# A change to a kernel

A Trainium2 kernel in Tile. Each change is traced through the code before it is run; then its result is given, and at the end why.

## The inputs

From the reference program:

~~~python
D_MODEL = 1024
BATCH = 1
SEQ = 1024
DEPTH = 1
SSD_EXPAND = 2
SSD_D_INNER = SSD_EXPAND * D_MODEL
SSD_HEAD_DIM = 64
SSD_N_HEADS = SSD_D_INNER // SSD_HEAD_DIM
SSD_N_GROUPS = 4
SSD_HEADS_PER_GROUP = SSD_N_HEADS // SSD_N_GROUPS
SSD_D_STATE = 128
SSD_CONV_WIDTH = 4
SSD_CHUNK = 128
SSD_CONV_DIM = SSD_D_INNER + 2 * SSD_N_GROUPS * SSD_D_STATE
DT_MIN = 1e-3
DT_MAX = 1e-1
SC_WIDTH = D_MODEL
SC_CONV_WIDTH = 3
N_BRANCHES = 2
D_FF = 2816
FFN_CONV_WIDTH = 3
EPS = 1e-6
IN_SPLIT_SIZES = (SSD_D_INNER, SSD_CONV_DIM, SSD_N_HEADS,
                  SC_WIDTH, SC_WIDTH, SC_WIDTH, N_BRANCHES * D_MODEL)
D_IN_PROJ = sum(IN_SPLIT_SIZES)
kernel_name = "hybrid_ssd_shortconv_adaln_block"
_drawn_inputs = setup_inputs
def setup_inputs(seed: int = 0) -> dict:
    key = jax.random.key(seed)
    ks = jax.random.split(key, 32)
    f32 = jnp.float32
    def dense(k, fan_in, fan_out, scale=1.0):
        return jax.random.normal(k, (DEPTH, fan_in, fan_out), f32) * (scale * fan_in ** -0.5)
    def gain(k, n):
        return 1.0 + 0.05 * jax.random.normal(k, (DEPTH, n), f32)
    def small(k, shape, s=0.02):
        return s * jax.random.normal(k, shape, f32)
    u = jax.random.uniform(ks[8], (DEPTH, SSD_N_HEADS), f32)
    dt0 = jnp.exp(u * (np.log(DT_MAX) - np.log(DT_MIN)) + np.log(DT_MIN))
    dt_bias = dt0 + jnp.log(-jnp.expm1(-dt0))
    a_log = jnp.log(jax.random.uniform(ks[9], (DEPTH, SSD_N_HEADS), f32, 1.0, 16.0))
    return {
        "x": jax.random.normal(ks[0], (BATCH, SEQ, D_MODEL), f32),
        "c": jax.random.normal(ks[1], (BATCH, D_MODEL), f32),
        "ada_w": dense(ks[2], D_MODEL, 6 * D_MODEL, 0.5),
        "ada_b": small(ks[3], (DEPTH, 6 * D_MODEL)),
        "mix_pre_g": gain(ks[4], D_MODEL),
        "mix_post_g": gain(ks[5], D_MODEL),
        "w_in": dense(ks[6], D_MODEL, D_IN_PROJ),
        "ssd_conv_w": jax.random.normal(ks[7], (DEPTH, SSD_CONV_WIDTH, SSD_CONV_DIM), f32) * SSD_CONV_WIDTH ** -0.5,
        "ssd_conv_b": small(ks[10], (DEPTH, SSD_CONV_DIM)),
        "ssd_dt_bias": dt_bias,
        "ssd_a_log": a_log,
        "ssd_d": 1.0 + 0.1 * jax.random.normal(ks[11], (DEPTH, SSD_N_HEADS), f32),
        "ssd_norm_g": gain(ks[12], SSD_D_INNER),
        "w_ssd_out": dense(ks[13], SSD_D_INNER, D_MODEL),
        "sc_conv_w": jax.random.normal(ks[14], (DEPTH, SC_CONV_WIDTH, SC_WIDTH), f32) * SC_CONV_WIDTH ** -0.5,
        "w_sc_out": dense(ks[15], SC_WIDTH, D_MODEL),
        "w_o": dense(ks[16], D_MODEL, D_MODEL),
        "ffn_pre_g": gain(ks[17], D_MODEL),
        "ffn_post_g": gain(ks[18], D_MODEL),
        "w_up": dense(ks[19], D_MODEL, 2 * D_FF),
        "ffn_conv_w": jax.random.normal(ks[20], (DEPTH, FFN_CONV_WIDTH, 2 * D_FF), f32) * FFN_CONV_WIDTH ** -0.5,
        "ffn_conv_b": small(ks[21], (DEPTH, 2 * D_FF)),
        "w_down": dense(ks[22], D_FF, D_MODEL),
    }
def setup_inputs(seed=0):
    import zlib
    import numpy as np
    out = dict(_drawn_inputs(seed))
    spreads = {}
    factors = {'mix_post_g': 3.4,
     'ssd_conv_b': 8.0,
     'ssd_d': 4.643,
     'ssd_norm_g': 6.223,
     'ffn_pre_g': 2.99,
     'ffn_post_g': 3.975,
     'ffn_conv_b': 7.261}
    for name, (base, spread) in spreads.items():
        noise = np.random.default_rng([zlib.crc32(name.encode()), seed]).standard_normal(out[name].shape)
        drawn = base * np.exp(spread * noise) if base else spread * noise
        out[name] = __import__('jax').numpy.asarray(drawn.astype(out[name].dtype))
    for name, factor in factors.items():
        out[name] = (out[name] * factor).astype(out[name].dtype)
    return out
~~~

## The kernel

This version passes the check below. Parts that the changes do not touch are left out, as marked.

~~~python
from contextlib import ExitStack
import concourse.bass as bass
import concourse.tile as tile
from concourse import mybir
from concourse.masks import make_identity
from concourse._compat import with_exitstack
F32 = mybir.dt.float32
F32R = mybir.dt.float32r
BF16 = mybir.dt.bfloat16
AF = mybir.ActivationFunctionType
ALU = mybir.AluOpType
P = 128
T = 1024
D = 1024
KT = D // P
NG = 4
NCH = 8
DFF = 2816
KF = DFF // P
EPS = 1e-6
# ... lines 21 to 27 left out
def hybrid_kernel(ctx: ExitStack, tc: tile.TileContext, x, pack, ada_w, w_in,
                  w_ssd, w_sc, w_o, w_up, w_down, out):
    nc = tc.nc
    V, S, G, PE, SY = nc.vector, nc.scalar, nc.gpsimd, nc.tensor, nc.sync
    const = ctx.enter_context(tc.tile_pool(name="const", bufs=1))
    rawp = ctx.enter_context(tc.tile_pool(name="rawp", bufs=4))
# ... lines 34 to 36 left out
    small = ctx.enter_context(tc.tile_pool(name="small", bufs=4))
    dram = ctx.enter_context(tc.tile_pool(name="dram", bufs=1, space=bass.MemoryType.DRAM))
    class Scope:
        def __init__(self):
            self.es = ExitStack()
        def pool(self, name, bufs, **kw):
            return self.es.enter_context(tc.tile_pool(name=name, bufs=bufs, **kw))
        def psum(self, name, bufs):
            return self.pool(name, bufs, space=bass.MemoryType.PSUM)
        def close(self):
            self.es.close()
    cur = {}
    def evt(name):
        return ev.tile([P, T], F32, tag="ev", name=name)
    def qt(name):
        return qp.tile([P, 512], F32, tag="q", name=name)
    def bank(name):
        return cur["sp"].tile([P, 512], F32, tag="sp", name=name)
    def double(name):
        return cur["pm"].tile([P, 2, 512], F32, tag="mm", name=name)
    def kept(ins):
        return tc.keep_in_program_order(ins)
    npack = sum(n for _, n in PACK)
    pk = const.tile([P, npack], F32, name="pk")
# ... lines 61 to 63 left out
    for nm, n in PACK:
        cv[nm] = pk[:, off:off + n]
        off += n
    ident = const.tile([P, P], F32, name="ident")
    make_identity(nc, ident)
    ones = const.tile([P, P], F32, name="ones")
# ... lines 70 to 75 stand in the diff
    ysc_d = [dram.tile([P, T], F32, name=f"ysc_d{i}") for i in range(KT)]
    gate_d = [dram.tile([P, T], F32, name=f"gate_d{i}") for i in range(16)]
    f_d = [dram.tile([P, T], F32, name=f"f_d{i}") for i in range(KF)]
    x1_d = [dram.tile([P, D], F32, name=f"x1_d{i}") for i in range(NCH)]
    g_d = dram.tile([P, D], F32, name="g_d")
# ... lines 81 to 91 stand in the diff
        SY.dma_start(raw, src)
        return raw
    def split(src, hi, lo):
        S.copy(hi, src)
        V.tensor_sub(lo, src, hi.bitcast(F32))
    def load_split(src, name):
        raw = load_raw(src, name)
        hi = cur["wp"].tile([P, T], F32R, tag="hi", name=name + "_hi")
        lo = cur["wp"].tile([P, T], F32R, tag="lo", name=name + "_lo")
        split(raw, hi, lo)
        return [(hi[:, k * P:(k + 1) * P], lo[:, k * P:(k + 1) * P]) for k in range(8)]
    def small_split(src, name):
        hi = cur["ws"].tile([P, 512], F32R, tag="whi", name=name + "_hi")
        lo = cur["ws"].tile([P, 512], F32R, tag="wlo", name=name + "_lo")
        split(src, hi, lo)
        return [(hi[:, k * P:(k + 1) * P], lo[:, k * P:(k + 1) * P]) for k in range(4)]
    def gemm_into(ps, A, W):
        n = len(A)
        for k in range(n):
            wh, wl = W[k]
            for th in range(2):
                ah, al = A[k][th]
                PE.matmul(ps[th], wh, ah, start=(k == 0), stop=False)
                PE.matmul(ps[th], wh, al, start=False, stop=False)
            for th in range(2):
                PE.matmul(ps[th], wl, A[k][th][0], start=False, stop=(k == n - 1))
    def gemm(A, W, name):
        ps = cur["pm"].tile([P, 2, 512], F32, tag="mm", name=name)
        gemm_into([ps[:, 0, :], ps[:, 1, :]], A, W)
        return ps.rearrange("p a b -> p (a b)")
    def product(ps, A, W, first):
        for k in range(4):
            wh, wl = W[k]
            ah, al = A[k]
            skip = not first
            PE.matmul(ps, wh, ah, start=(first and k == 0), stop=False, skip_group_check=skip)
# ... lines 128 to 200 stand in the diff
        return pool.tile([P, 512], F32R, tag="sx", name=name)
    def split_act(src, name, pool=None):
        d = (new_act(name + "h", pool), new_act(name + "l", pool))
        split(src, *d)
        return d
# ... lines 206 to 211 stand in the diff
                pc = load_raw(ada_w[k * P:(k + 1) * P, i * D:(i + 1) * D], f"{name}_p{k}")
            for h in range(2):
                if early:
                    src = cur["ws"].tile([P, 512], F32, tag="whi", name=f"{name}_p{k}_{h}")
                    SY.dma_start(src, ada_w[k * P:(k + 1) * P, i * D + h * 512:i * D + h * 512 + 512])
                else:
                    src = pc[:, h * 512:h * 512 + 512]
                if k == 0:
# ... lines 220 to 234 stand in the diff
            r = v
        return r
    def plus_one(r, g):
# ... lines 238 to 247 stand in the diff
            d = qt(f"{name}_d{hf}")
            for j in range(4):
                V.tensor_scalar(d[:, j * P:(j + 1) * P], ident, r[:, hf * 4 + j:hf * 4 + j + 1], None, op0=ALU.mult)
            ds.append(d)
        yield
        ps = double(f"{name}_bc")
        for hf in range(2):
            PE.matmul(ps[:, hf, :], ones, ds[hf], start=True, stop=True)
            sl = slice(hf * 512, hf * 512 + 512)
            if dst is not None:
                S.copy(dst[:, sl], ps[:, hf, :])
            else:
                e = qt(f"{name}_e{hf}")
                S.copy(e, ps[:, hf, :])
# ... lines 262 to 282 stand in the diff
            if engines[k % len(engines)] == "A":
                S.activation(t, ps, AF.Identity, scale=s[:, k:k + 1], bias=b[:, k:k + 1])
            else:
                V.tensor_scalar(t, ps, s[:, k:k + 1], b[:, k:k + 1], op0=ALU.mult, op1=ALU.add)
            yield t
    def build_lower(ts, A, name, alloc, plain=None):
        keep = {"21": [], "s1": []}
        for k, t in enumerate(ts):
            if k < 4:
                keep["21"].append(t)
                if plain is not None:
                    SY.dma_start(a21_d[k], t)
                    plain.append(split_act(t, f"{name}21_{k}", cur["sx"]))
            else:
                A["22"].append(split_act(t, f"{name}22_{k}"))
                u = alloc(f"{name}_ks1_{k}")
                G.tensor_tensor(u, t, keep["21"][k - 4], op=ALU.add)
                keep["s1"].append(u)
        return keep
    def split_s1(A, keep, name):
        A["s1"] = [split_act(t, f"{name}s1_{k}") for k, t in enumerate(keep["s1"])]
    def build_upper(ts, A, keep, name):
        s2, s3, s4 = [], [], []
        for k, t in enumerate(ts):
            if k < 4:
                A["11"].append(split_act(t, f"{name}11_{k}"))
                s2.append(cur["sx"].tile([P, 512], F32, tag="sx", name=f"{name}_s2_{k}"))
                G.tensor_tensor(s2[k], keep["s1"][k], t, op=ALU.subtract)
                s3.append(qt(f"{name}_s3_{k}"))
                V.tensor_sub(s3[k], t, keep["21"][k])
            else:
                A["12"].append(split_act(t, f"{name}12_{k}"))
                V.tensor_sub(t, t, s2[k - 4])
                s4.append(t)
        return s2, s3, s4
    def finish_upper(A, sums, name):
        s2, s3, s4 = sums
        A["s2"] = [split_act(t, f"{name}s2_{k}", None if k < 2 else cur["sx"]) for k, t in enumerate(s2)]
        A["s4"] = [split_act(t, f"{name}s4_{k}", cur["sx"]) for k, t in enumerate(s4)]
        A["s3"] = [split_act(t, f"{name}s3_{k}", cur["sx"]) for k, t in enumerate(s3)]
    def operands():
        return {n: [] for n in ("11", "12", "22", "s1", "s2", "s3", "s4")}
    def pair_scope():
# ... lines 326 to 334 stand in the diff
        xs = []
        for j in range(4):
            i = th * 4 + j
            src = x[i * P:(i + 1) * P, :]
            if th:
                xt = evt(f"x{i}")
# ... lines 341 to 347 stand in the diff
    xs1 = load_x(1)
    s1 = plus_one(ada_chan(1, "sc1", True), "mix_pre_g")
    xs0 = load_x(0)
    sh1 = ada_chan(0, "sh1", True)
    def sxt(name):
        return cur["sx"].tile([P, 512], F32, tag="sx", name=name)
    A1 = operands()
    a21 = []
    keep = build_lower(channels(xs1, 1, s1, sh1, "h", lambda k, n: sxt(n) if k < 4 else qt(n)), A1, "h", sxt, a21)
    split_s1(A1, keep, "h")
    sums = build_upper(channels(xs0, 0, s1, sh1, "h"), A1, keep, "h")
    finish_upper(A1, sums, "h")
# ... lines 360 to 366 stand in the diff
            S.activation(dtv[:, th * 512:th * 512 + 512], pss[th], AF.Identity, bias=cv["dt_bias"])
    def dt_phase():
        nega = const.tile([P, 1], F32, name="nega")
        S.activation(nega, cv["a_log"], AF.Exp)
        V.tensor_scalar(nega, nega, -1.0, None, op0=ALU.mult)
        for th in range(2):
            v = dtv[:, th * 512:th * 512 + 512]
            e = qt(f"dt_e{th}")
            V.scalar_tensor_tensor(e, v, -1.0, v, op0=ALU.mult, op1=ALU.min)
            S.activation(e, e, AF.Exp)
            u = qt(f"dt_u{th}")
            V.tensor_scalar(u, e, 1.0, None, op0=ALU.add)
            l = qt(f"dt_l{th}")
            S.activation(l, u, AF.Ln)
            V.tensor_scalar(v, v, 0.0, None, op0=ALU.max)
            V.tensor_add(v, v, l)
            V.scalar_tensor_tensor(e, u, -1.0, e, op0=ALU.add, op1=ALU.subtract)
# ... lines 384 to 386 left out
            a = qt(f"dt_a{th}")
            V.tensor_scalar(a, v, nega, None, op0=ALU.mult)
            cs = qt(f"dt_cs{th}")
            for c in range(4):
                sl = slice(c * P, (c + 1) * P)
                V.tensor_tensor_scan(cs[:, sl], ones, a[:, sl], 0.0, op0=ALU.mult, op1=ALU.add)
            SY.dma_start(acs_d[th * 4:th * 4 + 4].rearrange("c h l -> h c l"),
                         cs[0:32, :].rearrange("h (c l) -> h c l", c=4))
            st = qt(f"dt_st{th}")
            V.tensor_copy(st[0:32, :], cs[0:32, :])
            V.tensor_copy(st[32:64, :], v[32:64, :])
            S.copy(st[64:96, :], cs[64:96, :])
            for c in range(4):
                sl = slice(c * P, (c + 1) * P)
                S.activation(st[96:128, sl], cs[96:128, sl], AF.Exp, scale=-1.0,
                             bias=cs[96:128, c * P + P - 1:c * P + P])
# ... lines 403 to 416 stand in the diff
            w = cv["ssd_w"][:, t * 4:t * 4 + 4]
            v = evt(f"xv{t}")
            S.activation(v, u, AF.Identity, scale=w[:, 3:4], bias=cv["ssd_b"][:, t:t + 1])
            for k in (2, 1, 0):
                s = 3 - k
                V.scalar_tensor_tensor(v[:, s:], u[:, :T - s], w[:, k:k + 1], v[:, s:], op0=ALU.mult, op1=ALU.add)
# ... lines 423 to 429 stand in the diff
    for g in range(NG):
        for j in range(0, 6, 2):
            xbc_pair(g, j)
        if g == 0:
            sts = list(dt_phase())
        for j in range(0, 4, 2):
            z_pair(g, j)
        if g == 1:
# ... lines 438 to 443 stand in the diff
    cur["pm"] = pss.psum("pm", 2)
    cur["sp"] = pss.psum("sp", 4)
    for k in range(4):
        t = qt(f"a21r{k}")
        SY.dma_start(t, a21_d[k])
        a21[k] = split_act(t, f"a21b_{k}")
    A1p = [(A1["11"][k], a21[k]) for k in range(4)] + [(A1["12"][k], A1["22"][k]) for k in range(4)]
    ph = Scope()
    ld = ph.pool("ld", 2)
    sw = ph.pool("sw", 1)
    mask = sw.tile([P, P], F32, name="mask")
    G.memset(mask, 1.0)
    G.affine_select(out=mask, in_=mask, pattern=[[1, P]], base=0, channel_multiplier=-1,
                    compare_op=ALU.is_ge, fill=0.0)
    def bc(ap, n):
        return ap.unsqueeze(2).to_broadcast([P, ap.shape[1], n])
    pend = []
    late = []
    def ssd_norm():
# ... lines 463 to 469 stand in the diff
    def ssd_late():
        rs, pn, y2, yo, g, c = late.pop(0)
        kept(PE.matmul(pn[:, 0:P], ones, rs, start=True, stop=True))
        V.tensor_tensor(y2, y2, pn[:, 0:P].unsqueeze(1).to_broadcast([P, 4, P]), op=ALU.mult)
        if c % 2 == 1:
            SY.dma_start(y_d[g][:, :, (c - 1) * P:(c + 1) * P], yo)
    def ssd_group(g):
        state = None
        xb = zt = yo = None
        for c in range(NCH):
            nm = f"{g}_{c}"
            if c % 2 == 0:
                tsl = slice(c * P, c * P + 256)
                xb = ld.tile([P, 6, 256], F32, tag="xb", name=f"xb{nm}")
                SY.dma_start(xb, xbc_d[g][:, :, tsl])
                zt = ld.tile([P, 4, 256], F32, tag="zt", name=f"zt{nm}")
                SY.dma_start(zt, z_d[g][:, :, tsl])
                yo = ld.tile([P, 4, 256], F32, tag="yo", name=f"yo{nm}")
            cs = slice((c % 2) * P, (c % 2) * P + P)
            hs = slice(g * 8, g * 8 + 8)
            E = ld.tile([P, 8, P], F32, tag="E", name=f"E{nm}")
            SY.dma_start(E.rearrange("p h l -> p (h l)"),
                         acs_d[c, hs, :].rearrange("h l -> (h l)").partition_broadcast(P))
            if c > 0:
                Cs = sw.tile([P, 8, P], F32, tag="Cs", name=f"Cs{nm}", bufs=2)
                S.activation(Cs, E, AF.Exp)
                V.tensor_tensor(Cs, Cs, xb[:, 5, cs].unsqueeze(1).to_broadcast([P, 8, P]), op=ALU.mult)
            if c < NCH - 1 and c > 0:
                cd = small.tile([P, 8], F32, tag="cd", name=f"cd{nm}")
                S.activation(cd, E[:, :, P - 1], AF.Exp)
# ... lines 500 to 519 left out
            V.tensor_tensor(E, E, sm.unsqueeze(1).to_broadcast([P, 8, P]), op=ALU.mult)
            yield
            pt = bank(f"y{nm}")
            for j in range(4):
                def ymm(o, lhs, rhs, first, last):
                    return PE.matmul(pt[o * 64:o * 64 + 64, j * P:j * P + P], lhs[:, 2 * j + o, :], rhs[:, 2 * j + o, :],
                                     start=first, stop=last)
                for o in range(2):
                    ins = ymm(o, xdt, E, True, c == 0)
                if c > 0:
                    for o in range(2):
                        ins = ymm(o, state, Cs, False, True)
            tc.keep_in_program_order(ins)
            if c < NCH - 1:
                pst = bank(f"st{nm}")
                PE.matmul(pst, Bt, xw.rearrange("p h d -> p (h d)"), start=True, stop=True)
                pst = pst.rearrange("p (h d) -> p h d", h=8)
                ns = sw.tile([P, 8, 64], F32, tag="state", name=f"state{nm}", bufs=2)
                if c > 0:
                    G.tensor_tensor(ns, state, bc(cd, 64), op=ALU.mult)
                    V.tensor_tensor(ns, pst, ns, op=ALU.add)
                else:
                    S.copy(ns, pst)
                state = ns
            if late:
                ssd_late()
            if pend:
                ssd_norm()
            y2 = yo[:, :, cs]
            for i in range(4):
                V.scalar_tensor_tensor(yo[:, i, cs], xb[:, i, cs], cv["ssd_d"][:, g * 4 + i:g * 4 + i + 1],
# ... lines 551 to 557 stand in the diff
    def sc_tile(i):
        W = load_split(w_in[41 + i * 3], f"wsc{i}")
        pc = gemm(A1p, W, f"scc{i}")
        ct = evt(f"sct{i}")
        S.copy(ct, pc)
        yield
        W = load_split(w_in[41 + i * 3 + 1], f"wsh{i}")
        ph = gemm(A1p, W, f"sch{i}")
        V.tensor_tensor(ct, ph, ct, op=ALU.mult)
        w = cv["sc_w"][:, i * 3:i * 3 + 3]
        u = evt(f"scu{i}")
        S.activation(u, ct, AF.Copy, scale=w[:, 2:3])
        for k in (1, 0):
            s = 2 - k
            V.scalar_tensor_tensor(u[:, s:], ct[:, :T - s], w[:, k:k + 1], u[:, s:], op0=ALU.mult, op1=ALU.add)
        yield
        W = load_split(w_in[41 + i * 3 + 2], f"wsb{i}")
        pb = gemm(A1p, W, f"scb{i}")
        V.tensor_tensor(u, pb, u, op=ALU.mult)
        SY.dma_start(ysc_d[i], u)
        yield
    def gate_tile(i):
        W = load_split(w_in[65 + i], f"wg{i}")
        ps = gemm(A1p, W, f"gps{i}")
        u = evt(f"gu{i}")
        S.activation(u, ps, AF.Tanh, scale=0.5)
        SY.dma_start(gate_d[i], u)
        yield
    def projections():
        for i in range(8):
            yield from sc_tile(i)
# ... lines 589 to 593 left out
        for _ in ssd_group(g):
# ... lines 595 to 601 left out
    for _ in proj:
# ... lines 603 to 605 left out
    pss = Scope()
    cur["pm"] = pss.psum("pm4", 4)
    cur["sp"] = None
    ph = Scope()
    gp = ph.pool("gp", 1)
    b2 = ph.pool("b2", 27)
    G1 = gp.tile([P, D], F32, name="G1")
    def slot(pool, name):
        if pool is act:
            return act.tile([P, 512], F32R, tag="act", name=name)
        return pool.tile([P, 512], F32R, tag="b2", name=name)
    def reload_split(src, g, pool, name):
        t = qt(name + "_r")
        SY.dma_start(t, src)
        d = (slot(pool, name + "h"), slot(pool, name + "l"))
        if g is None:
            split(t, *d)
        else:
            S.activation(d[0], t, AF.Copy, scale=g)
            V.scalar_tensor_tensor(d[1], t, g, d[0].bitcast(F32), op0=ALU.mult, op1=ALU.subtract)
        return d
    def mm3(ps, A, W, k, n):
        (ah, al), (wh, wl) = A, W
        PE.matmul(ps, wh, ah, start=(k == 0), stop=False)
        PE.matmul(ps, wh, al, start=False, stop=False)
        return PE.matmul(ps, wl, ah, start=False, stop=(k == n - 1))
    def branch_loads(th):
        tsl = slice(th * 512, th * 512 + 512)
        Ay = [reload_split(y_d[k // 4][:, k % 4, tsl], cv["norm_g"][:, k:k + 1], b2 if k < 13 else act, f"y{th}_{k}")
              for k in range(16)]
# ... lines 636 to 642 stand in the diff
            gts = []
            for o in range(2):
                gt = qt(f"gt{th}_{i}_{o}")
                SY.dma_start(gt, gate_d[2 * i + o][:, tsl])
# ... lines 647 to 656 stand in the diff
                V.scalar_tensor_tensor(gts[o], gts[o], 1.0, ps[:, o, :], op0=ALU.add, op1=ALU.mult)
            V.tensor_add(gts[0], gts[0], gts[1])
            pool = act if i < 7 or th == 0 else b2
            d = (slot(pool, f"mix{th}_{i}h"), slot(pool, f"mix{th}_{i}l"))
# ... lines 661 to 669 stand in the diff
            (mh, ml), (wh, wl) = mix[k], W[k]
            js = slice(j * P, (j + 1) * P)
            ps = pss_[j]
            for oh in range(2):
                os = slice(oh * 512, oh * 512 + 512)
                PE.matmul(ps[:, oh, :], mh[:, js], wh[:, os], start=(k == 0), stop=False)
                PE.matmul(ps[:, oh, :], mh[:, js], wl[:, os], start=False, stop=False)
            for oh in range(2):
                os = slice(oh * 512, oh * 512 + 512)
                PE.matmul(ps[:, oh, :], ml[:, js], wh[:, os], start=False, stop=(k == KT - 1))
        for k in range(KT):
            raw = load_raw(w_o[k * P:(k + 1) * P, :], f"wo{th}_{k}")
            wh = cur["wp"].tile([P, T], F32R, tag="hi", name=f"woh{th}_{k}")
# ... lines 683 to 709 stand in the diff
        return ts
# ... lines 711 to 733 stand in the diff
            t = qt(f"h2r{k}")
            ins = SY.dma_start(t, h2_d[k])
            tc.add_manual_dep(ins.ins, done[0].ins.name,
                              mybir.DependencyInfo(mybir.DependencyClass.Sync, mybir.DependencyReason.DATA),
                              reason="after the branches")
            yield t
    A2 = operands()
# ... lines 741 to 754 stand in the diff
            w = cv["ffn_w"][:, t * 3:t * 3 + 3]
            v = evt(f"uv{i}_{j}")
            S.activation(v, us[j], AF.Identity, scale=w[:, 2:3], bias=cv["ffn_b"][:, t:t + 1])
            for k in (1, 0):
                s = 2 - k
                V.scalar_tensor_tensor(v[:, s:], us[j][:, :T - s], w[:, k:k + 1], v[:, s:], op0=ALU.mult, op1=ALU.add)
            if j == 0:
                S.activation(v, v, AF.Silu)
            vs.append(v)
# ... lines 764 to 769 stand in the diff
    gp = ph.pool("gp", 1)
    cur["sp"] = ph.psum("b8", 8)
    G2 = gp.tile([P, D], F32, name="G2")
    SY.dma_start(G2, g_d)
    LAST = 5
    def down_mm(pss, op, j, k):
        fh, fl, wh, wl = op
        js = slice(j * P, (j + 1) * P)
        for oh in range(2):
            os = slice(oh * 512, oh * 512 + 512)
            PE.matmul(pss[j][oh], fh[:, js], wh[:, os], start=(k == 0), stop=False)
            PE.matmul(pss[j][oh], fh[:, js], wl[:, os], start=False, stop=False)
        for oh in range(2):
            os = slice(oh * 512, oh * 512 + 512)
            PE.matmul(pss[j][oh], fl[:, js], wh[:, os], start=False, stop=(k == KF - 1))
    for th in range(2):
        pss = [[bank(f"dps{th}_{j}_{oh}") for oh in range(2)] for j in range(4)]
        ops = []
        for k in range(KF):
            raw = qt(f"fr{th}_{k}")
            SY.dma_start(raw, f_d[k][:, th * 512:th * 512 + 512])
            fh = new_act(f"fh{th}_{k}")
            if k % 2:
                fl = fa.tile([P, 512], F32R, tag="fa", name=f"fl{th}_{k}")
            else:
                fl = new_act(f"fl{th}_{k}")
            split(raw, fh, fl)
            wr = load_raw(w_down[k * P:(k + 1) * P, :], f"wd{th}_{k}")
            wh = wd.tile([P, T], F32R, tag="hi", name=f"wd_hi{th}_{k}")
            wl = wd.tile([P, T], F32R, tag="lo", name=f"wd_lo{th}_{k}")
            split(wr, wh, wl)
            ops.append((fh, fl, wh, wl))
            if k < KF - LAST:
                for j in range(4):
                    down_mm(pss, ops[k], j, k)
        for j in range(4):
            i = th * 4 + j
            for k in range(KF - LAST, KF):
                down_mm(pss, ops[k], j, k)
            xt = load_raw(x1_d[i], f"x1r{i}")
# ... lines 810 to 816 stand in the diff
    ph.close()
def _layout(a):
    import numpy as np
    def g(n):
        return np.asarray(a[n])
    def cm(v):
        return v.reshape(-1, P).T
    xbc0, dt0, b0, c0, h0, g0 = 2048, 5120, 5152, 6176, 7200, 8224
    w = g("w_in")[0]
# ... lines 826 to 838 left out
    w_in = np.concatenate([tiles(wdt, [0]), tiles(w, cols)])
    ws = g("w_ssd_out")[0]
    oc = [i * P for i in range(8)]
    w_ssd = np.concatenate([tiles(ws[:1024], oc), tiles(ws[1024:], oc)])
    w_sc = tiles(g("w_sc_out")[0], oc)
    w_up = tiles(g("w_up")[0], [j * DFF + i * P for i in range(KF) for j in range(2)])
# ... lines 845 to 876 left out
def kernel(**inputs):
# ... lines 878 to 881 left out
    for name, a in zip(_NAMES, _layout(inputs)):
        arrays[f"in_{name}_dram"] = a
        args.append(nc.dram_tensor(f"in_{name}_dram", a.shape, mybir.dt.from_np(a.dtype), kind="ExternalInput").ap())
    args.append(nc.dram_tensor("out_0_dram", (1, T, D), F32, kind="ExternalOutput").ap())
# ... lines 886 to 889 left out
~~~

## The check

Each version is built for the chip and then run in the instruction-level simulator with its race detector on. The run must end, and the outputs must be finite and agree with the reference within bounds. A version can fail by a data race, a semaphore race, a deadlock, NaN or inf, wrong values, a read of memory that it has not written, or a refusal by the build. The simulator fills memory that was never written with NaN and refuses most reads of bytes that still belong to an earlier tile. Tile gives a tile its slot at its first write; tiles of one tag take their slots in the order in which the code first writes them, while other ready work may be reordered; a deadlock over slots is found when the kernel is built.

## Change 1, to the kernel above

~~~diff
--- before.py
+++ after.py
@@ -70,6 +70,8 @@
     G.memset(ones, 1.0)
     nhalf = const.tile([P, 1], F32, name="nhalf")
     G.memset(nhalf, -0.5)
+    epst = const.tile([P, 1], F32, name="epst")
+    G.memset(epst, EPS)
     xbc_d = [dram.tile([P, 6, T], F32, name=f"xbc_d{g}") for g in range(NG)]
     z_d = [dram.tile([P, 4, T], F32, name=f"z_d{g}") for g in range(NG)]
     y_d = [dram.tile([P, 4, T], F32, name=f"y_d{g}") for g in range(NG)]
@@ -81,11 +83,13 @@
     h2_d = [dram.tile([P, 512], F32, name=f"h2_d{k}") for k in range(KT)]
     a21_d = [dram.tile([P, 512], F32, name=f"a21_d{k}") for k in range(4)]
     acs_d = dram.tile([NCH, 32, P], F32, name="acs_d")
-    def rstd_from(ss, n, name):
-        m = small.tile([P, 1], F32, tag="ms", name=name + "_m")
-        V.tensor_scalar(m, ss, 1.0 / n, EPS, op0=ALU.mult, op1=ALU.add)
+    def rstd_from(ms, name, ready=False):
         r = small.tile([P, 1], F32, tag="rstd", name=name)
-        G.tensor_tensor(r, m, nhalf, op=ALU.pow)
+        if not ready:
+            m = small.tile([P, 1], F32, tag="ms", name=name + "_m")
+            G.tensor_tensor(m, ms, epst, op=ALU.add)
+            ms = m
+        G.tensor_tensor(r, ms, nhalf, op=ALU.pow)
         return r
     def load_raw(src, name):
         raw = rawp.tile([P, T], F32, tag="raw", name=name + "_raw")
@@ -128,73 +132,84 @@
             PE.matmul(ps, wh, al, start=False, stop=False, skip_group_check=skip)
             ins = PE.matmul(ps, wl, ah, start=False, stop=(k == 3), skip_group_check=skip)
         return ins
-    last = [None]
-    def pair_early(A, src0, src1, name):
-        st = {}
-        r0 = load_raw(src0, name + "_0")
-        r1 = load_raw(src1, name + "_1")
-        b11, b21, b12, b22 = r0[:, 0:512], r0[:, 512:T], r1[:, 0:512], r1[:, 512:T]
-        t1, w1 = sub_split(b12, b11, name + "_t1")
-        t2, st["w2"] = sub_split(b22, t1, name + "_t2")
-        _, w4 = sub_split(b21, t2, name + "_t4")
-        st["p5"] = bank(name + "_p5")
-        product(st["p5"], A["s1"], w1, True)
-        st["q5"] = qt(name + "_q5")
-        S.copy(st["q5"], st["p5"])
-        p4 = bank(name + "_p4")
-        product(p4, A["22"], w4, True)
-        st["q4"] = qt(name + "_q4")
-        S.copy(st["q4"], p4)
-        st["r"] = (r0, r1)
-        return st
-    def sub_split(a, b, name):
-        t = cur["ws"].tile([P, 512], F32, tag="t", name=name, bufs=3)
-        V.tensor_sub(t, a, b)
-        return t, small_split(t, name)
-    def pair(A, src0, src1, name, st=None):
-        r0, r1 = st["r"] if st else (load_raw(src0, name + "_0"), load_raw(src1, name + "_1"))
-        b11, b21, b12, b22 = r0[:, 0:512], r0[:, 512:T], r1[:, 0:512], r1[:, 512:T]
-        w11 = small_split(b11, name + "_b11")
-        w21 = small_split(b21, name + "_b21")
-        if st:
-            w2, p5 = st["w2"], st["p5"]
-        else:
-            t1, w1 = sub_split(b12, b11, name + "_t1")
-            t2, w2 = sub_split(b22, t1, name + "_t2")
-        w22 = small_split(b22, name + "_b22")
-        _, w3 = sub_split(b22, b12, name + "_t3")
-        if not st:
-            _, w4 = sub_split(b21, t2, name + "_t4")
-        p1 = bank(name + "_p1")
-        p2 = bank(name + "_p2")
-        if not st:
-            p5 = bank(name + "_p5")
-        u0 = evt(name + "_u0")
-        u1 = evt(name + "_u1")
-        product(p1, A["11"], w11, True)
-        q1 = qt(name + "_q1")
-        S.copy(q1, p1)
-        product(p2, A["12"], w21, True)
-        V.tensor_tensor(u0[:, 0:512], p2, q1, op=ALU.add)
-        if st:
-            q5 = st["q5"]
-        else:
-            product(p5, A["s1"], w1, True)
-            q5 = qt(name + "_q5")
-            S.copy(q5, p5)
-        product(p1, A["s2"], w2, False)
-        q6 = qt(name + "_q6")
-        S.copy(q6, p1)
-        product(p5, A["s4"], w22, False)
-        V.tensor_tensor(u1[:, 0:512], p5, q6, op=ALU.add)
-        last[0] = product(p1, A["s3"], w3, False)
-        V.tensor_tensor(u1[:, 512:T], p1, q5, op=ALU.add)
-        if st:
-            V.tensor_tensor(u0[:, 512:T], p1, st["q4"], op=ALU.add)
-        else:
-            last[0] = product(p1, A["22"], w4, False)
-            S.copy(u0[:, 512:T], p1)
-        return u0, u1
+    last = [None, None]
+    class Pair:
+        def __init__(self, A, src0, src1, name, raws=None):
+            self.A, self.name = A, name
+            r0, r1 = raws or (load_raw(src0, name + "_0"), load_raw(src1, name + "_1"))
+            self.src = {"11": r0[:, 0:512], "21": r0[:, 512:T], "12": r1[:, 0:512], "22": r1[:, 512:T]}
+            self.W, self.q = {}, {}
+            self.d = self.e = self.u = None
+        def block(self, key):
+            if key not in self.src:
+                x, y = {"t1": ("12", "11"), "t2": ("22", "t1"), "t3": ("22", "12"), "t4": ("21", "t2")}[key]
+                x, y = self.block(x), self.block(y)
+                t = cur["ws"].tile([P, 512], F32, tag="t", name=f"{self.name}_{key}", bufs=3)
+                V.tensor_sub(t, x, y)
+                self.src[key] = t
+            return self.src[key]
+        def weights(self, *keys):
+            for key in keys:
+                if key not in self.W:
+                    self.W[key] = small_split(self.block(key), f"{self.name}_{key}")
+        def forget(self):
+            for key in ("t1", "t2"):
+                self.src.pop(key, None)
+        def main(self, i):
+            if self.d is None:
+                self.d = double(self.name + "_p")
+            return self.d[:, i, :]
+        def side(self, i):
+            if self.e is None:
+                self.e = double(self.name + "_s")
+            return self.e[:, i, :]
+        def out(self, o, h):
+            if self.u is None:
+                self.u = evt(self.name + "_u0"), evt(self.name + "_u1")
+            return self.u[o][:, h * 512:h * 512 + 512]
+        def keep(self, key, ps):
+            self.q[key] = qt(f"{self.name}_q{key}")
+            S.copy(self.q[key], ps)
+        def mul(self, ps, a, key, first):
+            self.weights(key)
+            ins = product(ps, self.A[a], self.W[key], first)
+            last[0] = ins
+        def p1(self):
+            if "1" not in self.q:
+                self.mul(self.main(0), "11", "11", True)
+                self.keep("1", self.main(0))
+        def p2(self):
+            self.mul(self.side(0), "12", "21", True)
+            V.tensor_tensor(self.out(0, 0), self.side(0), self.q["1"], op=ALU.add)
+        def p4(self):
+            self.mul(self.side(1), "22", "t4", True)
+            self.keep("4", self.side(1))
+        def p5(self):
+            if "5" not in self.q:
+                self.mul(self.main(1), "s1", "t1", True)
+                self.keep("5", self.main(1))
+        def finish(self, with_p2=True):
+            if with_p2:
+                self.weights("11", "21", "t1", "t2", "22", "t3")
+                self.p1()
+                self.p2()
+            else:
+                self.weights("t1", "t2", "22", "t3")
+            if "4" not in self.q:
+                self.weights("t4")
+            self.p5()
+            self.mul(self.main(0), "s2", "t2", False)
+            self.keep("6", self.main(0))
+            self.mul(self.main(1), "s4", "22", False)
+            V.tensor_tensor(self.out(1, 0), self.main(1), self.q["6"], op=ALU.add)
+            self.mul(self.main(0), "s3", "t3", False)
+            V.tensor_tensor(self.out(1, 1), self.main(0), self.q["5"], op=ALU.add)
+            if "4" in self.q:
+                V.tensor_tensor(self.out(0, 1), self.main(0), self.q["4"], op=ALU.add)
+            else:
+                self.mul(self.main(0), "22", "t4", False)
+                last[1] = S.copy(self.out(0, 1), self.main(0))
+            return self.u
     def new_act(name, pool=None):
         if pool is None:
             return act.tile([P, 512], F32R, tag="act", name=name)
@@ -206,6 +221,7 @@
     csil = const.tile([P, 8], F32, name="csil")
     S.activation(csil, cv["c"], AF.Silu)
     def ada_steps(i, name, early=False):
+        r = const.tile([P, 8], F32, name=name + "_c")
         acc = [qt(f"{name}_acc{h}") for h in range(2)]
         for k in range(KT):
             if not early:
@@ -220,15 +236,13 @@
                     V.tensor_scalar(acc[h], src, csil[:, 0:1], None, op0=ALU.mult)
                 else:
                     V.scalar_tensor_tensor(acc[h], src, csil[:, k:k + 1], acc[h], op0=ALU.mult, op1=ALU.add)
-        r = const.tile([P, 8], F32, name=name + "_c")
-        yield r
-        if early:
-            ps = cur["ax"].tile([P, 512], F32, tag="ax", name=name + "_ps")
-        else:
-            ps = double(name + "_ps")[:, 0, :]
+            if k % 2:
+                yield r
+        ps = double(name + "_ps")[:, 0, :]
         for j in range(KT):
             PE.matmul(ps[:, j:j + 1], acc[j // 4][:, (j % 4) * P:(j % 4 + 1) * P], ones[:, 0:1], start=True, stop=True)
         V.tensor_add(r, ps[:, 0:8], cv["ada_b"][:, i * 8:(i + 1) * 8])
+        yield r
     def ada_chan(i, name, early=False):
         r = None
         for v in ada_steps(i, name, early):
@@ -238,10 +252,8 @@
         V.scalar_tensor_tensor(r, r, 1.0, cv[g], op0=ALU.add, op1=ALU.mult)
         return r
     def ada_gate(i, g, name, dst=None, dram_dst=None):
-        steps = ada_steps(i, name)
-        r = next(steps)
-        yield
-        next(steps, None)
+        for r in ada_steps(i, name):
+            yield
         V.tensor_mul(r, r, cv[g])
         ds = []
         for hf in range(2):
@@ -262,21 +274,18 @@
                 SY.dma_start(dram_dst[:, sl], e)
         yield
     junk = const.tile([P, D], BF16, name="junk")
-    def sumsq(src, name, keep=False):
+    def meansq(src, name, keep=False):
         ss = small.tile([P, 1], F32, tag="ss", name=name)
-        ins = S.activation(junk, src, AF.Square, accum_out=ss)
+        ins = S.activation(junk, src, AF.Square, scale=D ** -0.5, accum_out=ss)
         if keep:
             kept(ins)
         return ss
     def channels(tiles, th, s, b, name, alloc=None, engines="A"):
         dbl = None
         for k in range(KT):
-            if cur["sp"] is not None:
-                ps = bank(f"{name}_t{th}_{k}")
-            else:
-                if k % 2 == 0:
-                    dbl = double(f"{name}_t{th}_{k}")
-                ps = dbl[:, k % 2, :]
+            if k % 2 == 0:
+                dbl = double(f"{name}_t{th}_{k}")
+            ps = dbl[:, k % 2, :]
             for j in range(4):
                 PE.transpose(ps[:, j * P:(j + 1) * P], tiles[j][:, k * P:(k + 1) * P], ident)
             t = (alloc or (lambda k, n: qt(n)))(k, f"{name}_a{th}_{k}")
@@ -326,9 +335,9 @@
         ph = Scope()
         cur["sx"] = ph.pool("sx", 20)
         cur["ws"] = ph.pool("ws", 7)
-        cur["sp"] = ph.psum("b7", 7)
-        cur["ax"] = ph.psum("ax", 1)
         return ph
+    pss = Scope()
+    cur["pm"] = pss.psum("pm0", 4)
     ph = pair_scope()
     tokS = const.tile([P, NCH, 4, 32], F32, name="tokS")
     def load_x(th):
@@ -341,7 +350,7 @@
                 SY.dma_start(xt, src)
             else:
                 xt = load_raw(src, f"x{i}")
-            r = rstd_from(sumsq(xt, f"xss{i}"), D, f"xr{i}")
+            r = rstd_from(meansq(xt, f"xss{i}"), f"xr{i}")
             V.tensor_scalar(xt, xt, r, None, op0=ALU.mult)
             xs.append(xt)
         return xs
@@ -360,7 +369,8 @@
     def dt_gemm():
         raw = load_raw(w_in[0], "wdt")
         W = small_split(raw[:, 0:512], "wdt0") + small_split(raw[:, 512:T], "wdt1")
-        pss = [bank("dtps0"), bank("dtps1")]
+        d = double("dtps")
+        pss = [d[:, 0, :], d[:, 1, :]]
         Ap = [(A1["11"][k], a21[k]) for k in range(4)] + [(A1["12"][k], A1["22"][k]) for k in range(4)]
         gemm_into(pss, Ap, W)
         for th in range(2):
@@ -403,14 +413,14 @@
             yield st
     def dt_finish(sts):
         for th in range(2):
-            ps = bank(f"tokps{th}")
+            ps = double(f"tokps{th}")[:, 0, :]
             for j in range(4):
                 tc.keep_in_program_order(PE.transpose(ps[:, j * P:(j + 1) * P], sts[th][:, j * P:(j + 1) * P], ident))
             V.tensor_copy(tokS[:, th * 4:th * 4 + 4], ps.rearrange("p (c q h) -> p c q h", c=4, q=4))
     dtv = evt("dtv")
     dt_gemm()
     def xbc_pair(g, j):
-        us = pair(A1, w_in[1 + g * 10 + j], w_in[1 + g * 10 + j + 1], f"x{g}_{j}")
+        us = Pair(A1, w_in[1 + g * 10 + j], w_in[1 + g * 10 + j + 1], f"x{g}_{j}").finish()
         for o in range(2):
             u = us[o]
             t = g * 6 + j + o
@@ -423,7 +433,7 @@
             S.activation(v, v, AF.Silu)
             SY.dma_start(xbc_d[g][:, j + o, :], v)
     def z_pair(g, j):
-        us = pair(A1, w_in[1 + g * 10 + 6 + j], w_in[1 + g * 10 + 7 + j], f"z{g}_{j}")
+        us = Pair(A1, w_in[1 + g * 10 + 6 + j], w_in[1 + g * 10 + 7 + j], f"z{g}_{j}").finish()
         for o in range(2):
             S.activation(us[o], us[o], AF.Silu)
             SY.dma_start(z_d[g][:, j + o, :], us[o])
@@ -438,6 +448,7 @@
             tc.keep_in_program_order(last[0])
             dt_finish(sts)
     ph.close()
+    pss.close()
     wps = Scope()
     cur["wp"] = wps.pool("wp", 2)
     pss = Scope()
@@ -463,7 +474,9 @@
         sq, y2, nm, yo, g, c = pend.pop(0)
         pn = bank(f"nrm{nm}")
         kept(PE.matmul(pn[:, P:P + 1], sq[:, 0, :], ones[:, 0:1], start=True, stop=True))
-        r = rstd_from(pn[:, P:P + 1], 512, f"yr{nm}")
+        ms = small.tile([P, 1], F32, tag="ms", name=f"ym{nm}")
+        V.tensor_scalar(ms, pn[:, P:P + 1], EPS, None, op0=ALU.add)
+        r = rstd_from(ms, f"yr{nm}", True)
         rs = sw.tile([P, P], F32, tag="rs", name=f"rs{nm}")
         V.tensor_scalar(rs, ident, r, None, op0=ALU.mult)
         late.append((rs, pn, y2, yo, g, c))
@@ -551,7 +564,7 @@
                                        pt[:, i * P:(i + 1) * P], op0=ALU.mult, op1=ALU.add)
             V.tensor_tensor(y2, y2, zt[:, :, cs], op=ALU.mult)
             sq = sw.tile([P, 4, P], F32, tag="sq", name=f"sq{nm}")
-            S.activation(sq, y2, AF.Square)
+            S.activation(sq, y2, AF.Square, scale=512 ** -0.5)
             V.tensor_tensor(sq[:, 0:2, :], sq[:, 0:2, :], sq[:, 2:4, :], op=ALU.add)
             V.tensor_tensor(sq[:, 0, :], sq[:, 0, :], sq[:, 1, :], op=ALU.add)
             pend.append((sq, y2, nm, yo, g, c))
@@ -636,7 +649,9 @@
         As = [reload_split(ysc_d[k][:, tsl], None, act, f"ys{th}_{k}") for k in range(KT)]
         return Ay, As
     done = {}
-    def branches(th, Ay, As, extra):
+    def branch_weights(th, i, h):
+        return load_split(w_ssd[h * 8 + i], f"wy{th}_{i}_{h}")
+    def branches(th, Ay, As, extra, first=()):
         tsl = slice(th * 512, th * 512 + 512)
         mix = []
         for i in range(KT):
@@ -647,10 +662,12 @@
                 gts.append(gt)
             ps = double(f"bps{th}_{i}")
             for h in range(2):
-                W = load_split(w_ssd[h * 8 + i], f"wy{th}_{i}_{h}")
+                W = first[h] if i == 0 and h < len(first) else branch_weights(th, i, h)
+                next(extra, None)
                 for k in range(8):
                     mm3(ps[:, 0, :], Ay[h * 8 + k], W[k], h * 8 + k, 16)
             W = load_split(w_sc[i], f"ws{th}_{i}")
+            next(extra, None)
             for k in range(8):
                 done[th] = mm3(ps[:, 1, :], As[k], W[k], k, 8)
             for o in range(2):
@@ -661,9 +678,10 @@
             S.activation(d[0], gts[0], AF.Copy, scale=0.5)
             V.scalar_tensor_tensor(d[1], gts[0], 0.5, d[0].bitcast(F32), op0=ALU.mult, op1=ALU.subtract)
             mix.append(d)
-            next(extra, None)
+        for _ in extra:
+            pass
         return mix
-    def out_half(th, mix):
+    def out_half(th, mix, last_k, ahead=None):
         pss_ = [double(f"ops{th}_{j}") for j in range(4)]
         W = []
         def mm(j, k):
@@ -683,27 +701,29 @@
             wl = cur["wp"].tile([P, T], F32R, tag="lo", name=f"wol{th}_{k}")
             split(raw, wh, wl)
             W.append((wh, wl))
-            if k < KT - 2:
+            if k < KT - last_k:
                 for j in range(4):
                     mm(j, k)
+        if ahead:
+            ahead()
         ts, xts, rs = [], [], []
         def second(j):
             i = th * 4 + j
             t = ts[j]
             V.scalar_tensor_tensor(t, t, rs[j], xts[j], op0=ALU.mult, op1=ALU.add)
             SY.dma_start(x1_d[i], t)
-            r2 = rstd_from(sumsq(t, f"o2s{i}", True), D, f"o2r{i}")
+            r2 = rstd_from(meansq(t, f"o2s{i}", True), f"o2r{i}")
             V.tensor_scalar(t, t, r2, None, op0=ALU.mult)
         for j in range(4):
             i = th * 4 + j
-            for k in (KT - 2, KT - 1):
+            for k in range(KT - last_k, KT):
                 mm(j, k)
             xts.append(load_raw(x[i * P:(i + 1) * P, :], f"xr{i}"))
             pf = pss_[j].rearrange("p a b -> p (a b)")
             ts.append(evt(f"ot{i}"))
-            ss = sumsq(pf, f"oss{i}", True)
+            ss = meansq(pf, f"oss{i}", True)
             V.tensor_tensor(ts[j], pf, G1, op=ALU.mult)
-            rs.append(rstd_from(ss, D, f"or{i}"))
+            rs.append(rstd_from(ss, f"or{i}"))
             if j:
                 second(j - 1)
         second(3)
@@ -711,23 +731,24 @@
     def mod_steps():
         yield from ada_gate(2, "mix_post_g", "gt1", dst=G1)
         for nm, i in (("sc2", 4), ("sh2", 3)):
-            steps = ada_steps(i, nm)
-            mod2[nm] = next(steps)
-            yield
-            next(steps, None)
+            for mod2[nm] in ada_steps(i, nm):
+                yield
             if nm == "sc2":
                 plus_one(mod2[nm], "ffn_pre_g")
-            yield
     def late_steps(xn):
         yield
         for k, t in enumerate(channels(xn, 1, mod2["sc2"], mod2["sh2"], "f")):
             SY.dma_start(h2_d[k], t)
+            if k % 2:
+                yield
         yield from ada_gate(5, "ffn_post_g", "gt2", dram_dst=g_d)
     mod2 = {}
     m1 = branches(1, *branch_loads(1), mod_steps())
-    xn = out_half(1, m1)
-    m0 = branches(0, *branch_loads(0), late_steps(xn))
-    xn = out_half(0, m0)
+    first = []
+    xn = out_half(1, m1, 1, lambda: first.extend(branch_weights(0, 0, h) for h in range(1)))
+    m0 = branches(0, *branch_loads(0), late_steps(xn), first)
+    raws = []
+    xn = out_half(0, m0, 2, lambda: raws.extend(load_raw(w_up[i], f"u0_{i}") for i in range(2)))
     s2, sh2 = mod2["sc2"], mod2["sh2"]
     def lower():
         for k in range(KT):
@@ -741,14 +762,20 @@
     keep = build_lower(lower(), A2, "f", lambda n: act.tile([P, 512], F32, tag="act", name=n))
     split_s1(A2, keep, "f")
     ph.close()
-    pss.close()
     wps.close()
     ph = pair_scope()
-    early = [pair_early(A2, w_up[2 * i], w_up[2 * i + 1], f"u{i}") for i in range(2)]
-    sums = build_upper(channels(xn, 0, s2, sh2, "f", engines="AV"), A2, keep, "f")
+    def start(i, raws=None):
+        p = Pair(A2, w_up[2 * i], w_up[2 * i + 1], f"u{i}", raws)
+        if i < 2:
+            p.weights("t1", "t2", "t4")
+            p.p5()
+            p.p4()
+        return p
+    early = [start(0, raws), start(1)]
+    sums = build_upper(channels(xn, 0, s2, sh2, "f"), A2, keep, "f")
     finish_upper(A2, sums, "f")
     for i in range(KF):
-        us = pair(A2, w_up[2 * i], w_up[2 * i + 1], f"u{i}", early[i] if i < 2 else None)
+        us = (early[i] if i < 2 else start(i)).finish()
         vs = []
         for j in range(2):
             t = j * KF + i
@@ -764,6 +791,7 @@
         V.tensor_mul(vs[0], vs[0], vs[1])
         SY.dma_start(f_d[i], vs[0])
     ph.close()
+    pss.close()
     ph = Scope()
     wd = ph.pool("wd", 5)
     fa = ph.pool("fa", 14)
@@ -810,7 +838,7 @@
             t = evt(f"dt{i}")
             S.copy(t[:, 0:512], pss[j][0])
             V.tensor_copy(t[:, 512:T], pss[j][1])
-            r = rstd_from(sumsq(t, f"dss{i}"), D, f"dr{i}")
+            r = rstd_from(meansq(t, f"dss{i}"), f"dr{i}")
             V.scalar_tensor_tensor(t, t, r, G2, op0=ALU.mult, op1=ALU.mult)
             V.tensor_add(t, t, xt)
             SY.dma_start(out[0, i * P:(i + 1) * P, :], t)
~~~

### Trace

1. The diff in order:
   - `epst`, `rstd_from`, `meansq`: the 1/n moves into the Square's scale; tags `ms`, `rstd`, `ss`.
   - `pair_early`/`pair` become class `Pair`: two `double` tiles per pair (tag `mm`, two banks each) in place of single banks.
   - `ada_steps`, `ada_gate`, `mod_steps`: a yield after every second k; `ps` always from `double`.
   - `channels`: always `double`.
   - `pair_scope`: loses the 7-bank and 1-bank PSUM pools; a `pm0` pool of 4 doubles is added around it.
   - `dt_gemm`, `dt_finish`: doubles.
   - `ssd_norm`: EPS added from PSUM on V, `ready=True`; Square scaled by `512 ** -0.5`.
   - `branches`, `out_half`: `first`, `last_k`, `ahead` (tags `hi`, `lo`, `raw`).
   - FFN up: `pss.close()` moves after the loop; `start(i, raws)` replaces `pair_early`.
   - Tail: `meansq`.

2. Norm arithmetic. Does any mean change value? `S.activation(junk, src, AF.Square, scale=D ** -0.5, accum_out=ss)` sums (x/32)^2 = x^2/1024, and every source is 1024 wide. The Trainium skill's ScalarE page gives `func(scale * in + bias)`, so the scale is squared. `rstd_from` adds `epst`, memset to EPS beforehand, then takes the power with `nhalf`. For the SSD, four 128-row tiles are scaled by 1/512, then EPS is added on V. V reads the PSUM column; GpSimd sees only SBUF `ms`. The values agree.

3. Product groups inside `Pair.finish`. `main(0)` takes 11·11 with start, is copied as q1, accumulates s2·t2 (q6), then s3·t3. `main(1)` takes s1·t1 with start, is copied as q5, then accumulates s4·22. These sums match the old p1 and p5. In the non-early case 22·t4 adds into `main(0)` after `main(0)` has been read for `out(1, 1)`. In the early case `out(0, 1)` adds q4, as before. `side(0)` and `side(1)` are each one 2 KiB bank (512 fp32), so one group's start clears only its own bank. The algebra closes.

4. Weight slots in `ws`. A plain pair writes hi tiles for 11, 21, t1, t2, 22, t3, t4: seven against 7 buffers. Tag `t` has 3: t1, t2, t3 first, then t4 takes t1's slot once t2's subtraction and t1's split have read it; t2 remains for t4. Early pairs write three hi tiles each, 6 of 7, and both t1 and t4 weights end with p5 and p4. No wait points forward here.

5. First phase in `pm0`. It holds 4 doubles of 2 banks, all 8 banks. `ada_chan`, then `channels` with one double per two k, then `dt_gemm` with one, then per pair d and e: two live, so the next pair can have its two. `dt_finish` takes one double per th, written and then read by V. Each tile is completed by work that needs no later tile. The phase runs.

6. `for mod2[nm] in ada_steps(i, nm)` stores the same r at every yield, and `for _ in extra: pass` drains the rest. Is `mod2["sc2"]` complete before `late_steps`? `mod_steps` is drained inside `branches(1, ...)`, so yes. `ada_gate` leaves r bound to the only tile. The depth of `qp` stands in left-out lines, so accumulators held across yields cannot be counted against it.

7. `ahead`. In `out_half(1, m1, 1, ...)`, W[7] holds one of the 2 `hi` slots, and `branch_weights(0, 0, 0)` takes the other, freed by k = 6, whose matmuls are already issued. In `out_half(0, m0, 2, ...)`, `raws` takes 2 of 4 `raw` slots. The x tiles then rotate through the other two: `second(0)`, issued in trip j = 1, reads xr0 before xr2 is needed in trip 2. This closes.

8. FFN-up start: which PSUM pool is in force? `pss.close()` is no longer called before `pair_scope()`, and `pair_scope` no longer sets `cur["sp"]`. `cur["pm"]` is therefore still `pss.psum("pm4", 4)`: four slots for tag `mm`. The four `ops0_j` tiles of `out_half(0)` end with their own reads, so all four slots become free.

9. Tracing `early = [start(0, raws), start(1)]`. In `start(0)`, `p.p5()` calls `self.mul(self.main(1), "s1", "t1", True)`; `self.d` is None, so `double("u0_p")` is made, and its first write takes slot one. `p.p4()` calls `self.mul(self.side(1), "22", "t4", True)`, so `double("u0_s")` takes slot two. `start(1)` likewise takes slots three and four with `u1_p` and `u1_s`. Their operands, s1 and 22, come from `build_lower` and `split_s1`, so all four are really written. Live: 4 of 4.

10. Is any of the four released after `keep`? The release of a tile depends on all its accessors. `self.d` and `self.e` stay bound. `finish` later writes `self.main(0)` in p1, `self.side(0)` in `p2`, and `main(1)` with s4. `u0_p` and `u0_s` therefore have accessors inside `finish()` of pair 0, and `u1_p` and `u1_s` inside that of pair 1. Copying q5 and q4 out releases nothing, because the other half of each tile is still to be written.

11. What must come next? `sums = build_upper(channels(xn, 0, s2, sh2, "f"), A2, keep, "f")`. At k = 0 `channels` runs `dbl = double(...)`, the fifth tile of tag `mm`, and its first write is `PE.transpose(ps[:, j * P:(j + 1) * P], ...)`. With 4 slots it waits for one of `u0_p`, `u0_s`, `u1_p`, `u1_s`.

12. Can one of those finish without the fifth tile? In `finish`, p1 multiplies by `A["11"]`, and `A["11"].append(split_act(t, ...))` is filled in `build_upper` from the `t` that `channels` evacuates from `dbl`. p2 needs `A["12"]`, from the same generator at k of 4 and above. s2, s3 and s4 in `finish_upper` also derive from those tiles. So the early tiles wait on data from `dbl`, and `dbl` waits on their slots: a closed cycle.

13. Could reordering break it? Tiles of one tag are first written in code order, and the early tiles come first; even with `dbl` earlier, code order forbids it. The old code took p5 and p4 as single tiles of a 7-deep tag: p4's release came with its copy, and the two p5 banks left five for the transposes. Now p4's bank shares a tile with p2's.

14. Remaining places. The tail's `b8` pool opens after the moved `pss.close()`, so 8 banks are free. `wps.close()` before `pss.close()` concerns SBUF against PSUM pools; the Trainium skill does not say anything on pool closing order. `Pair.forget` is never called.

15. Weighing. The norm changes, products, weight slots and `ahead` loads hold. The slot cycle on `mm` at the start of the FFN-up phase depends on no timing: four held tiles, a fifth required to complete them. It is expected to be found over slots while the kernel is built, before any value exists. The forecast is deadlock.

Verdict before the run: it deadlocks (chance of passing: 4 in 100).

### Result

The version deadlocked.

~~~text
DeadlockException: Deadlock detected!
Tile f_t0_0_11480 (needed by I-11481, InstMatmult from kernel.py::290) is waiting for a slot of tag 'mm' of pool 'pm4' (bufs=4); all of that tag's slots are held by u0_p_11398, u0_s_11413, u1_p_11450, u1_s_11465.
Tile u3_0_raw_11979 (needed by I-11980, InstDMACopy from kernel.py::96) is waiting for a slot of tag 'raw' of pool 'rawp' (bufs=4); all of that tag's slots are held by u1_0_raw_11428, u1_1_raw_11430, u2_0_raw_11830, u2_1_raw_11832.
Tile u1_21_hi_11735 (needed by I-11737, InstTensorCopy from kernel.py::99) is waiting for a slot of tag 'whi' of pool 'ws' (bufs=7); all of that tag's slots are held by u0_11_hi_11632, u0_21_hi_11636, u0_22_hi_11640, u0_t2_hi_11388, u0_t3_hi_11646, u1_11_hi_11731, u1_t2_hi_11440.
Tile u2_t3_11858 (needed by I-11859, InstTensorTensor from kernel.py::148) is waiting for a slot of tag 't' of pool 'ws' (bufs=3); all of that tag's slots are held by u1_t3_11743, u2_t1_11842, u2_t2_11848.
If the tiles on a line above must be live at the same time, raise bufs= for their tag or give some of them another tag.
  line 914, in kernel: with tile.TileContext(nc) as tc:
~~~

## Trying a fix

Steps 9 to 12 found it: f_t0_0 needs one of the 4 'mm' slots that u0_p, u0_s, u1_p and u1_s hold. The 'whi', 't' and 'raw' lines are later work queued behind it. Moving p4 into main(0), before p1 restarts that bank, postpones both side tiles.

~~~diff
--- before.py
+++ after.py
@@ -183,6 +183,6 @@
             V.tensor_tensor(self.out(0, 0), self.side(0), self.q["1"], op=ALU.add)
         def p4(self):
-            self.mul(self.side(1), "22", "t4", True)
-            self.keep("4", self.side(1))
+            self.mul(self.main(0), "22", "t4", True)
+            self.keep("4", self.main(0))
         def p5(self):
             if "5" not in self.q:
~~~

Only u0_p and u1_p stay live across the transposes, so two of four slots serve the `channels` doubles and later the side tiles. After q4 is copied, p1 starts main(0) afresh; p5 lies in the other bank and keeps its sum. Weight tiles total six before pair 1 resumes: two t2 and four of pair 0. The main remaining risk is a later slot fault or wrong value that the build had not reached. Chance of passing: 87 in 100.

The patched version passed the check.

The run confirms that two fewer early `mm` tiles let the build finish, and that the other three waits needed no edit; the patched version was not run on a chip. The patch cures the fault. It gives up a separate bank: `p1` of an early pair now waits for the copy to q4. `side(1)` has no caller left, so half of each side tile is idle.

## Why change 1 failed

The check's text gives the rule: tiles of one tag are first written in code order, and a cycle over their slots is found at build time. A tile keeps its slot until its last accessor, so copying out one half of a `double` does not free it while the other half awaits a write. Before the change each early product had a bank of its own, freed or kept by itself.

On a chip. The build stops while the instructions are being ordered, so no program exists and nothing reaches a chip.

The trace in hindsight. The forecast was right, and steps 9 to 12 decided it. Recounted, step 13 also holds: seven single banks less two for p5 left five. Step 6 left the depth of `qp` open because its line is left out; the message lists no wait on that pool, and the patched version passed with the same accumulators.

To carry over. When tiles are merged into larger ones or opened early, count the tiles of each tag whose last access is still to come. Where the work which that access waits for needs a new tile of the same tag, check that a slot remains for it.
